# A change to a kernel

A Trainium2 kernel in raw Bass. Each change is traced through the code before it is run; then its result is given, and at the end why.

## The inputs

From the reference program:

~~~python
D_MODEL = 1024
BATCH = 1
SEQ = 256
DEPTH = 2
GRID_W = 64
CTX_LEN = 256
N_MOD = 9
NA_HEADS = 8
HEAD_DIM = 64
NA_WIDTH = NA_HEADS * HEAD_DIM
NA_KH = 8
NA_KW = 16
POOL_GROUPS = 4
POOL_CH = 128
POOL_WIDTH = POOL_GROUPS * POOL_CH
POOL_WINDOWS = (2, 4, 8, 16)
MIX_WIDTH = NA_WIDTH + POOL_WIDTH
IN_WIDTH = 3 * NA_WIDTH + POOL_WIDTH
D_FF = 2816
ROPE_THETA = 10000.0
ROPE_PAIRS = HEAD_DIM // 4
RMS_EPS = 1e-6
NEG_INF = -1e30
DEPTH_2 = 4
CHUNK = 64
N_MIXERS = 3
N_GLA = (DEPTH_2 + 2) // 3
N_MLA = (DEPTH_2 + 1) // 3
N_CONV = DEPTH_2 // 3
ALPHA = (2 * DEPTH_2) ** 0.25
BETA = (8 * DEPTH_2) ** -0.25
LN_EPS = 1e-5
PLE_DIM = 256
D_FF_2 = 4 * D_MODEL
MAX_OFFSET = 4096
GLA_HEADS = 4
GLA_DK = D_MODEL // 2 // GLA_HEADS
GLA_DV = D_MODEL // GLA_HEADS
GLA_GATE_RANK = 16
GLA_TAU = 16.0
GLA_HK = GLA_HEADS * GLA_DK
GLA_HV = GLA_HEADS * GLA_DV
GLA_SPLITS = [GLA_HK, 2 * GLA_HK, 2 * GLA_HK + GLA_HV, 2 * GLA_HK + GLA_HV + D_MODEL]
MLA_HEADS = 8
MLA_NOPE = 128
def setup_inputs(seed=0):
    out = dict(first_inputs(seed))
    for name, value in second_inputs(seed + 1).items():
        if name != "x":
            out[name + "_2"] = value
    return out
def setup_inputs(seed=0):
    import zlib
    import numpy as np
    out = dict(_drawn_inputs(seed))
    spreads = {}
    factors = {'b_mod': 3.867,
     'na_rpb': 8.0,
     'pool_scale': 3.437,
     'gla_b_gate_2': 7.887,
     'gla_norm_g_2': 8.0,
     'mla_q_norm_2': 8.0,
     'mla_kv_norm_2': 8.0}
    for name, (base, spread) in spreads.items():
        noise = np.random.default_rng([zlib.crc32(name.encode()), seed]).standard_normal(out[name].shape)
        drawn = base * np.exp(spread * noise) if base else spread * noise
        out[name] = __import__('jax').numpy.asarray(drawn.astype(out[name].dtype))
    for name, factor in factors.items():
        out[name] = (out[name] * factor).astype(out[name].dtype)
    return out
~~~

## The kernel

This version passes the check below. Parts that the changes do not touch are left out, as marked.

~~~python
from contextlib import ExitStack
import numpy as np
import concourse.bass as bass
from concourse import mybir
F32 = mybir.dt.float32
F32R = mybir.dt.float32r
I32 = mybir.dt.int32
ALU = mybir.AluOpType
ACT = mybir.ActivationFunctionType
AX = mybir.AxisListType
P = 128
D = 1024
DK = D // P
T = 256
TT = 2 * T
# ... lines 16 to 19 left out
FT = D_FF // P
GRID_W = 64
ROWS = T // GRID_W
NA_HEADS, HEAD_DIM, NA_KH, NA_KW = 8, 64, 8, 16
# ... lines 24 to 28 left out
CHUNK = 64
GLA_HEADS, GLA_DK, GLA_DV, GLA_RANK, GLA_TAU = 4, 128, 256, 16, 16.0
# ... lines 31 to 34 left out
RAW, CUT = 4, 2
# ... lines 36 to 42 left out
        self.sem, self.n = sem, 0
# ... lines 44 to 46 left out
class Place:
    def __init__(self):
        self.slot, self.side, self.tables, self.mod_layer, self.mod_slot = 0, 0, 0, 0, 0
        self.a_ready = None
# ... lines 51 to 56 stand in the diff
    "hi_ready",
    "slot_used",
# ... lines 59 to 83 left out
class Signals:
    def __init__(self, sems):
# ... lines 86 to 105 left out
        self.inverted = Signal(sems["inverted"])
# ... lines 107 to 162 left out
COL = {}
# ... lines 164 to 166 left out
def build(nc, A, out, upto=99):
    with ExitStack() as ctx:
        def sb(name, shape, dt=F32, scope=ctx):
            return scope.enter_context(nc.sbuf_tensor(name, shape, dt))
# ... lines 171 to 183 left out
        tmp_g = sb("tmp_g", [P, 2, TT])
        tmp_y = sb("tmp_y", [P, 2, TT])
        r_tmp = sb("r_tmp", [P, TT])
        rows_mod = r_tmp[:, :].rearrange("p (b c) -> p b c", c=SC)
        rows_first = tmp_y[:, 0, :].rearrange("p (b c) -> p b c", c=SC)
        m_raw = sb("m_raw", [P, 2, 4, SC])
        mod = sb("mod", [P, DEPTH * N_MOD * DK * 2])
# ... lines 191 to 196 stand in the diff
        stat = sb("stat", [P, 24])
        banks = ctx.enter_context(nc.psum_tensor("bank", [P, 8, 512], F32))
        bank = [banks[:, i, :] for i in range(8)]
# ... lines 200 to 216 left out
        with ExitStack() as h:
# ... lines 218 to 220 left out
            bias = sb("bias", [P, 2, NA_HEADS, T], F32, h)
# ... lines 222 to 252 left out
        with ExitStack() as h:
# ... lines 254 to 259 left out
            c_in = sb("c_in", [P, 4, T], F32, h)
# ... lines 261 to 276 left out
        rpb_pad = nc.dram_tensor("rpb_pad", [DEPTH, NA_HEADS * (2 * NA_KH - 1), 127], F32)
# ... lines 278 to 287 left out
        def walk(who, e):
# ... lines 289 to 319 left out
            def load(n, i, step, src, kt=DK, width=SC, view=None):
                if not sp:
                    return
                dst = w_raw[:, n % RAW, 0:kt, 0:width] if view is None else view(w_raw[:, n % RAW, :, :])
# ... lines 324 to 384 left out
            def mod_rows(i, j, per):
# ... lines 386 to 389 left out
                for half in range(2):
# ... lines 391 to 395 left out
                    if pe:
# ... lines 397 to 402 left out
                        src = m_raw[:, half, :, :] if own >= 0 else m_first[:, 2 * count + half, :, :]
# ... lines 404 to 411 left out
            def mod_turn(i, j, per):
# ... lines 413 to 421 left out
                if act:
                    e.wait_ge(S.mod_turned.sem, val(count + 1, i, per))
                    for m in range(2):
                        e.activation(part(mod[:], 2 * (t + m), i, 4 * per, 2), b[:, 2 * m:2 * m + 2], ACT.Identity,
                                     bias=part(cols[:], COL["b_mod"] + t + m, i, 2 * per, 1)).then_inc(S.mod_done.sem, 1)
# ... lines 427 to 515 left out
            def gate_up(w, t0, pairs, n, mod_per):
# ... lines 517 to 527 left out
                def body(i, p0, per):
                    for p in range(p0, p0 + per):
                        first = ready if p == 0 and i is None else None
                        s = base.slot + p * each - 1
                        for half in range(2):
# ... lines 533 to 547 left out
                            if act and half == 0:
                                for m in range(2):
                                    e.wait_ge(S.slot_used.sem, val(2 * s + m + 1, i, 2 * step))
                                    e.wait_ge(S.dve_evicted.sem, val(base.d + 2 * p - 1 + m, i, 2 * per))
                                    e.activation(tmp_g[:, m, 0:n], bank[m][:, 0:n], ACT.Silu).then_inc(S.act_evicted.sem, 1)
# ... lines 553 to 571 left out
            def to_z(n, add=False):
                def evict(i, p, per, used, b, ms):
                    for m in ms:
                        dst = part(z_f, (2 * p + m) * TT, i, 2 * per * TT, n)
                        if act and not add:
                            e.wait_ge(S.slot_used.sem, used(m))
                            e.activation(dst, b[m][:, 0:n], ACT.Copy).then_inc(S.act_evicted.sem, 1)
                        if dve and add:
                            e.wait_ge(S.slot_used.sem, used(m))
                            e.tensor_tensor(dst, dst, b[m][:, 0:n], ALU.add).then_inc(S.dve_evicted.sem, 1)
                return evict
            def copy_to(flat, width, n, scale=1.0, func=ACT.Copy):
                def evict(i, p, per, used, b, ms):
                    if act:
                        for m in ms:
                            e.wait_ge(S.slot_used.sem, used(m))
                            e.activation(part(flat, (2 * p + m) * width, i, 2 * per * width, n), b[m][:, 0:n],
                                         func, scale=scale).then_inc(S.act_evicted.sem, 1)
# ... lines 590 to 592 left out
            def token_major(w, first_col, slots, n, dst, between=None):
# ... lines 594 to 601 left out
                for s in range(slots):
# ... lines 603 to 618 left out
                    if dve:
                        e.wait_ge(S.slot_used.sem, 2 * nn + 2)
                        for t in range(tb):
                            e.tensor_copy(dst(t, s), bank[(s + turn) % 2 * tb + t][:, 0:SC]).then_inc(S.dve_evicted.sem, 1)
                    S.dve_evicted.n += tb
# ... lines 624 to 629 stand in the diff
                        if k >= 2:
                            e.wait_ge(S.pe.sem, S.pe.n if after_pairs and k % 2 == 0 else S.pe.n - 1)
                        if ready:
                            e.wait_ge(ready[0].sem, ready[1])
                        e.activation(tmp_g[:, k % 2, 0:n], src(k), ACT.Square).then_inc(S.act.sem, 1)
                    S.act.n += 1
                if pe:
                    if square or not ready:
# ... lines 638 to 645 stand in the diff
                if square:
                    if act:
# ... lines 648 to 650 left out
                        e.activation(pair, src(slice(k, k + 2)), ACT.Square).then_inc(S.act.sem, 1)
                    S.act.n += 1
                if dve:
                    if square:
# ... lines 655 to 659 left out
                    x, y = (pair[:, 0, :], pair[:, 1, :]) if square else (src(k), src(k + 1))
                    e.tensor_tensor(pair[:, 0, :], x, y, ALU.add).then_inc(S.dve.sem, 1)
# ... lines 662 to 668 stand in the diff
                    column_sum(src, k, tiles, n, square)
            def z_sums(n, by, square):
                base = by.n
                def sums(p):
                    if 2 * p + 2 < DK:
                        pair_sum(lambda k: z[:, k, 0:n], 2 * p, n, square, (by, base + 2 * p + 2))
                        return
# ... lines 676 to 701 stand in the diff
                else:
# ... lines 703 to 709 stand in the diff
                elif act or dve:
# ... lines 711 to 715 left out
                tiles = [(k, s, c) for k in range(DK) for s, c in streams(n)]
                lag = len(tiles) // DK + 1
                scaled, done = {}, {}
                for j in range(len(tiles) + lag):
                    if j < len(tiles):
# ... lines 721 to 727 stand in the diff
                            e.activation(a_hi[:, k, c], z[:, k, c], ACT.Identity, bias=shift[:, k, s:s + 1]).then_inc(S.act.sem, 1)
                        S.act.n += 1
                        scaled[j] = S.act.n
                    if j >= lag:
                        k, s, c = tiles[j - lag]
                        if dve:
                            e.wait_ge(S.act.sem, scaled[j - lag])
                            e.scalar_tensor_tensor(out=a_lo[:, k, c], in0=z[:, k, c], scalar=shift[:, k, s:s + 1],
                                                   in1=a_hi[:, k, c].bitcast(F32), op0=ALU.add,
                                                   op1=ALU.subtract).then_inc(S.dve.sem, 1)
                        S.dve.n += 1
                        done[k] = (S.dve, S.dve.n)
                at.a_ready = done
            def post_norm(layer, g_row, chunk, n, times):
                border()
                inverse_root(n, 1.0, 0)
# ... lines 744 to 746 left out
                tiles = [(k, s, c) for k in range(DK) for s, c in streams(n)]
                base = S.dve.n
                for j in range(len(tiles) + 1):
# ... lines 750 to 756 stand in the diff
                        e.tensor_tensor(xt[:, k, c], xt[:, k, c], z[:, k, c], ALU.add).then_inc(S.dve.sem, 1)
                S.dve.n += 2 * len(tiles)
                each = n // T
                at.x_ready = [min(base + 2 * ((k + 1) * each - 1) + 3, S.dve.n) for k in range(DK)]
            def hidden_ready(tiles):
# ... lines 762 to 764 left out
                at.a_ready = {tiles - 2: (S.hidden_lo, n - 1), tiles - 1: (S.hidden_lo, n)}
            def ffn(layer, f, n, mod_a, mod_down, mod_b, mod_down_b=0):
                pre_norm(layer, 4 * f, 6 * f, n, layer == 0 and f == 0)
                parts = [(0, 16), (16, FT - 16)] if n == TT else [(0, FT)]
                w_gu, w_d = A["w_ffn_gate_up"][layer, f], A["w_ffn_down"][layer, f]
                for j, (t0, tiles) in enumerate(parts):
                    gate_up(w_gu, t0, tiles // 2, n, (mod_a, mod_b)[j])
                    hidden_ready(tiles)
                    if dve:
                        e.wait_ge(S.act_evicted.sem, S.act_evicted.n)
# ... lines 775 to 780 stand in the diff
            def attention(pairs, keys, biased, bias, scores, values, p_buf, pt_buf, out_at, finish):
                U = 2 * pairs
                b_sc, b_bi, b_top = S.scored.n, S.biased.n, S.topped.n
                b_exp, b_inv, b_norm = S.exped.n, S.inverted.n, S.normed.n
# ... lines 785 to 792 left out
                def put_scores(u):
                    if u >= 2:
                        e.wait_ge(S.exped.sem, b_exp + u - 1)
                    for m in range(2):
                        parts = scores(u // 2, m, u % 2)
# ... lines 798 to 802 left out
                for t in range(U + 3):
                    if pe:
# ... lines 805 to 815 left out
                        if 0 <= t - 2 < U:
                            u = t - 2
                            pair, q = u // 2, u % 2
                            e.wait_ge(S.turned.sem, b_turn + u + 1)
                            if q == 0 and pair >= 2:
                                e.wait_ge(S.o_lo_done.sem, b_lo + pair - 1)
# ... lines 822 to 827 left out
                    if dve:
                        if t < U:
                            c = 10 + 2 * (t % 2)
                            e.wait_ge(S.scored.sem, b_sc + t + 1)
                            if biased:
                                local = score(t)[:, :, 0:biased]
                                e.tensor_tensor(local, local, bias(t // 2, t % 2), ALU.add).then_inc(S.biased.sem, 1)
                                e.wait_ge(S.biased.sem, b_bi + t + 1)
                            e.tensor_reduce(stat[:, c:c + 2], score(t), AX.X, ALU.max, negate=True).then_inc(S.topped.sem, 1)
                        if 0 <= t - 1 < U:
# ... lines 838 to 840 left out
                            e.reciprocal(stat[:, 18 + c:20 + c], stat[:, 14 + c:16 + c]).then_inc(S.inverted.sem, 1)
                            e.wait_ge(S.inverted.sem, b_inv + u + 1)
# ... lines 843 to 846 left out
                        if t >= 3 and (t - 3) % 2:
                            pair = (t - 3) // 2
                            e.wait_ge(S.o_hi_done.sem, b_hi + pair + 1)
                            e.tensor_tensor(finish(pair, a_lo), o_view(pair, side_by_side), finish(pair, a_hi).bitcast(F32),
                                            ALU.subtract).then_inc(S.o_lo_done.sem, 1)
                    if act:
# ... lines 853 to 862 left out
                        if t >= 3 and (t - 3) % 2:
                            pair = (t - 3) // 2
                            e.wait_ge(S.mixed.sem, b_mix + t - 2)
                            e.activation(finish(pair, a_hi), o_view(pair, side_by_side), ACT.Copy).then_inc(S.o_hi_done.sem, 1)
                        if 0 <= t - 1 < U:
# ... lines 868 to 871 left out
                            e.activation(pt_buf[:, u % 2, :, 0:keys], turned_bank(), ACT.Copy).then_inc(S.turned.sem, 1)
# ... lines 873 to 878 left out
            def o_view(pair, side_by_side):
                if side_by_side:
                    return bank[6 + pair % 2][:, 0:T]
                return bank[6 + pair % 2].rearrange("p (m t) -> p m t", t=T)
            def side_load(dst, src):
                if pool:
                    e.dma_start(dst, src).then_inc(side_sem, 16)
                at.side += 16
            def side_wait():
                e.wait_ge(side_sem, at.side)
# ... lines 889 to 900 stand in the diff
                    at.tables += 16
# ... lines 902 to 931 left out
                if act:
                    e.wait_ge(S.dve.sem, S.dve.n)
                    e.wait_ge(S.pool.sem, S.pool.n)
                    e.activation(c_pad[:, :, 0], vec("c", 0, DK), ACT.Silu).then_inc(S.act.sem, 1)
                    e.activation(c_pad[:, :, 1], vec("c_ctx", 0, DK), ACT.Silu).then_inc(S.act.sem, 1)
# ... lines 937 to 939 left out
            def turn_x():
                if pe:
                    side_wait()
                for j, (k, s) in enumerate((k, s) for k in range(DK) for s in range(2)):
# ... lines 944 to 954 left out
                    if act and s == 1:
                        e.wait_ge(S.pe.sem, S.pe.n)
                        e.activation(xt[:, k, T:TT], bank[j % 4][:, 0:T], ACT.Copy).then_inc(by.sem, 1)
# ... lines 958 to 1012 left out
            def pool_products(layer, n):
                base_p, base_a, base_d = S.pe.n, S.act.n, S.dve.n
                for g in range(4):
                    b = bank[6 + g % 2][:, 0:n]
                    scale = vec("pool_scale", layer * 4 + g)
# ... lines 1018 to 1024 left out
                    if act:
                        e.wait_ge(S.pe.sem, base_p + g + 1)
                        e.activation(a_hi[:, 4 + g, 0:n], b, ACT.Copy, scale=scale).then_inc(S.act.sem, 1)
                    if dve:
                        e.wait_ge(S.act.sem, base_a + g + 1)
                        e.scalar_tensor_tensor(out=a_lo[:, 4 + g, 0:n], in0=b, scalar=scale, in1=a_hi[:, 4 + g, 0:n].bitcast(F32),
                                               op0=ALU.mult, op1=ALU.subtract).then_inc(S.dve.sem, 1)
# ... lines 1032 to 1034 left out
            def mix(layer, last):
# ... lines 1036 to 1044 left out
                for qt in range(2):
                    for half in range(2):
                        qrow = 2 * qt + half
                        for kr in range(ROWS):
                            src = bass.AP(tensor=rpb_pad, offset=(layer * rpb_rows + NA_KH - 1 + kr - qrow) * 127,
                                          ap=[[1, GRID_W], [(2 * NA_KH - 1) * 127, NA_HEADS], [1, GRID_W]])
                            side_load(bias[half * GRID_W:(half + 1) * GRID_W, qt, :, kr * GRID_W:(kr + 1) * GRID_W], src)
                w = A["w_in"][layer]
                qk_f = qk[:].rearrange("p a t -> p (a t)")
                gemm(w, [(0, DK)], 2, 2, a_op(n), copy_to(qk_f, TT, n, HEAD_DIM ** -0.5), S.act_evicted)
                gemm(w, [(0, DK)], 2, 2, a_op(TT), copy_to(qk_f[:, 4 * TT:], TT, TT), S.act_evicted, first_col=NA_WIDTH)
# ... lines 1056 to 1061 stand in the diff
                for j in range(8):
                    c, b = slice(j * 512, j * 512 + 512), bank[4 + j % 2]
# ... lines 1064 to 1088 left out
                attention(NA_HEADS // 2, TT, T, lambda pair, q: bias[:, q, 2 * pair:2 * pair + 2, :],
                          lambda pair, m, q: [(qk[head_rows(m), pair, q * P:q * P + P], qk[head_rows(m), 4 + pair, :])],
                          na_values(0), prob, probT, na_out, lambda pair, buf: buf[:, pair, 0:T])
                if not last:
                    if not pool:
                        border(but=S.pool)
                    attention(NA_HEADS // 2, T, 0, None,
                              lambda pair, m, q: [(qk[head_rows(m), pair, T + q * P:T + q * P + P], qk[head_rows(m), 4 + pair, T:TT])],
                              na_values(2), prob, probT, na_out, lambda pair, buf: buf[:, pair, T:TT])
                if pe:
                    e.wait_ge(S.o_lo_done.sem, S.o_lo_done.n)
                pool_products(layer, n)
# ... lines 1101 to 1106 stand in the diff
                if not pool:
                    border()
# ... lines 1109 to 1111 left out
            def cut_x():
                done = {}
                for k in range(DK):
                    if act:
# ... lines 1116 to 1118 left out
                        e.activation(a_hi[:, k, 0:T], xt[:, k, 0:T], ACT.Copy).then_inc(S.act.sem, 1)
                    S.act.n += 1
                    if dve:
                        e.wait_ge(S.act.sem, S.act.n)
                        e.tensor_tensor(a_lo[:, k, 0:T], xt[:, k, 0:T], a_hi[:, k, 0:T].bitcast(F32), ALU.subtract).then_inc(S.dve.sem, 1)
                    S.dve.n += 1
                    done[k] = (S.dve, S.dve.n)
                at.a_ready = done
            def product_norm(w, kgs, rhs, row):
# ... lines 1128 to 1134 left out
                wm = matrix(w) if sp else None
                tile = lambda t: z[:, t, 0:T]
# ... lines 1137 to 1144 stand in the diff
                    if dve:
                        e.wait_ge(S.slot_used.sem, used)
# ... lines 1147 to 1163 left out
                def shift_pair(p):
                    if dve:
# ... lines 1166 to 1168 left out
                        for t in (2 * p, 2 * p + 1):
                            if p < 3:
                                e.tensor_tensor(tile(t), tile(t), centre, ALU.subtract).then_inc(S.dve.sem, 1)
                            else:
                                e.scalar_tensor_tensor(out=tile(t), in0=xt[:, t, 0:T], scalar=ALPHA, in1=centre, op0=ALU.mult,
                                                       op1=ALU.subtract).then_inc(S.dve.sem, 1)
                    S.dve.n += 2
                    shifted[p] = S.dve.n
                def square_pair(p):
                    if act:
# ... lines 1179 to 1181 left out
                        e.activation(pair_squares(p), z[:, 2 * p:2 * p + 2, 0:T], ACT.Square).then_inc(S.act.sem, 1)
                    S.act.n += 1
                    squared[p] = S.act.n
                def square_last(m):
                    if act:
# ... lines 1187 to 1189 left out
                        e.activation(tmp_g[:, 1, m * T:m * T + T], tile(6 + m), ACT.Square).then_inc(S.act.sem, 1)
# ... lines 1191 to 1196 left out
                    S.dve.n += 1
                    powered[p] = S.dve.n
# ... lines 1199 to 1205 stand in the diff
                        e.wait_ge(S.act.sem, at.projected)
                    total_of(centre_sum, pair_sum(0), S.dve, summed[0], True, True)
                    said.d = S.pe.n
                def totals_early():
                    total_of(power, squares_sum(0), S.dve, powered[0], True)
                    powered[0] = S.pe.n
                    total_of(mean, pair_sum(1), S.dve, summed[1], True)
                def totals_late():
                    total_of(power, squares_sum(1), S.dve, powered[1])
                    total_of(mean, pair_sum(2), S.dve, summed[2])
# ... lines 1216 to 1238 left out
                for p in range(4):
                    b = bank[2 * (p % 2):2 * (p % 2) + 2]
                    for g, (k0, kt) in enumerate(kgs):
# ... lines 1242 to 1260 left out
                        if p == 1 and g == 0:
                            if act:
                                e.wait_ge(S.pe.sem, S.pe.n)
                                e.activation(centre, centre_sum, ACT.Copy, scale=4.0).then_inc(S.act.sem, 1)
# ... lines 1265 to 1283 left out
                        if p < 3:
# ... lines 1285 to 1292 stand in the diff
                square_last(1)
                total_of(mean, tile(7), S.dve_evicted, base + 8, stop=True)
                of_mean = S.pe.n
# ... lines 1296 to 1338 stand in the diff
                            e.wait_ge(S.dve.sem, S.dve.n)
                            e.activation(a_hi[:, k, 0:T], tile(k), ACT.Identity, bias=vec("ln_b_2", row + k)).then_inc(S.act.sem, 1)
# ... lines 1341 to 1357 stand in the diff
                base = Counts(a=S.act_evicted.n, d=S.dve_evicted.n, h=S.hidden_hi.n, l=S.hidden_lo.n)
                def squared_relu(i, p, per, used, b, ms):
                    if act:
                        for m in ms:
                            e.wait_ge(S.slot_used.sem, used(m))
                            e.wait_ge(S.dve_evicted.sem, val(base.d + 2 * p - 1 + m, i, 2 * per))
                            e.activation(tmp_g[:, m, 0:T], b[m][:, 0:T], ACT.Relu).then_inc(S.act_evicted.sem, 1)
                    if dve:
                        for m in ms:
# ... lines 1367 to 1369 left out
                            e.tensor_tensor(tmp_y[:, m, 0:T], tmp_g[:, m, 0:T], tmp_g[:, m, 0:T], ALU.mult).then_inc(S.dve_evicted.sem, 1)
# ... lines 1371 to 1403 left out
            def ple_turn():
                base_p = S.pe.n
                for k in range(2):
# ... lines 1407 to 1415 left out
                    if act:
                        e.wait_ge(S.pe.sem, base_p + k + 1)
                        e.activation(p_hi[:, k, :], b, ACT.Copy).then_inc(S.act.sem, 1)
                    S.act.n += 1
                    if dve:
                        e.wait_ge(S.act.sem, S.act.n)
                        e.tensor_tensor(p_lo[:, k, :], b, p_hi[:, k, :].bitcast(F32), ALU.subtract).then_inc(S.dve.sem, 1)
# ... lines 1423 to 1487 left out
            def gla(j, i):
# ... lines 1489 to 1499 left out
                def decays():
# ... lines 1501 to 1520 left out
                    if act:
                        e.wait_ge(S.pe.sem, S.pe.n)
                        for h in range(GLA_HEADS):
                            e.activation(e_l[:, h, :], bank[4 + h % 2][:, (h // 2) * T:(h // 2) * T + T], ACT.Identity,
                                         bias=vec("gla_b_gate_2", j * GLA_HEADS + h)).then_inc(S.act.sem, 1)
# ... lines 1526 to 1566 left out
                     between=steps)
# ... lines 1568 to 1573 stand in the diff
                        for h in range(GLA_HEADS):
                            col = (c // 2 * GLA_HEADS + h) * CHUNK
# ... lines 1576 to 1583 left out
                if act:
                    e.wait_ge(S.pe.sem, S.pe.n)
                    for b in range(2):
                        e.activation(k_tok[:, b, :, :].rearrange("p h d -> p (h d)"), bank[4 + b][:, :], ACT.Copy).then_inc(S.act.sem, 1)
# ... lines 1588 to 1599 left out
                for c in range(4):
                    rows, tok = slice((c % 2) * CHUNK, (c % 2 + 1) * CHUNK), slice(c * CHUNK, (c + 1) * CHUNK)
                    if pe:
                        e.wait_ge(S.dve.sem, S.dve.n)
                        e.wait_ge(S.act.sem, S.act.n)
                        for h in range(GLA_HEADS):
                            for et in range(2):
                                dst = bank[h][:, et * T + c * CHUNK:et * T + (c + 1) * CHUNK]
# ... lines 1608 to 1631 left out
                for h in range(GLA_HEADS):
                    if act:
                        if h >= 2:
                            e.wait_ge(S.pe.sem, base_p + h - 1)
                        e.activation(tmp_g[:, h % 2, :], bank[h][:, :], ACT.Square).then_inc(S.act.sem, 1)
# ... lines 1637 to 1644 left out
                if act:
                    e.wait_ge(S.pe.sem, S.pe.n)
                    for b in range(2):
                        e.activation(flat(e_neg)[:, b * TT:b * TT + TT], bank[6 + b][:, :], ACT.Sqrt, bias=stat[:, 0:1],
                                     scale=D / GLA_DV).then_inc(S.act.sem, 1)
                S.act.n += 2
                rooted = S.act.n
                ple_project(i, (4, 5, 6, 7), (4, S.act, rooted))
                gated = {}
                for b in range(2):
                    if dve:
                        e.wait_ge(S.act.sem, rooted - 1 + b)
                        inv = flat(e_neg)[:, b * TT:b * TT + TT]
                        e.reciprocal(inv, inv).then_inc(S.dve.sem, 1)
# ... lines 1659 to 1680 left out
            def mla_angles():
# ... lines 1682 to 1684 left out
                for dst, quarter in ((cos_m, 0.25), (sin_m, 0.0)):
# ... lines 1686 to 1695 left out
                    one("act", lambda: e.activation(dst[:, :], r, ACT.Sin))
                one("dve", lambda: e.tensor_scalar(sin_m[:, :], sin_m[:, :], freq[:, 1:2], None, ALU.mult))
            def mla(j, i):
# ... lines 1699 to 1701 left out
                pos = A["positions_2"]
# ... lines 1703 to 1708 stand in the diff
                ple_turn()
# ... lines 1710 to 1715 left out
                if act:
                    e.wait_ge(S.slot_used.sem, 2 * at.slot)
                    e.activation(kr[64:128, 0, :], bank[4][64:128, 0:T], ACT.Copy).then_inc(S.act.sem, 1)
                    e.activation(kr[64:96, 1, :], bank[4][96:128, 0:T], ACT.Copy).then_inc(S.act.sem, 1)
                    e.activation(kr[96:128, 1, :], bank[4][64:96, 0:T], ACT.Copy).then_inc(S.act.sem, 1)
                S.act.n += 3
                e_border()
                for c, name in enumerate(("mla_q_norm_2", "mla_kv_norm_2")):
                    if pe or act:
                        e.wait_ge(S.dve.sem, S.dve.n)
                    column_sums(lambda k: c_in[:, 2 * c + k, :], 2, T, True)
                    inverse_root(T, D / 256, 0)
                    if c == 0:
                        ple_project(i, (0, 1, 2, 3))
                    if dve:
                        e.wait_ge(S.dve.sem, S.dve.n)
# ... lines 1732 to 1738 stand in the diff
                            e.wait_ge(S.dve.sem, S.dve.n)
                            e.activation(a_hi[:, k, 0:T], c_in[:, k, :], ACT.Copy).then_inc(S.act.sem, 1)
                        S.act.n += 1
                        if dve:
                            e.wait_ge(S.act.sem, S.act.n)
                            e.tensor_tensor(a_lo[:, k, 0:T], c_in[:, k, :], a_hi[:, k, 0:T].bitcast(F32), ALU.subtract).then_inc(S.dve.sem, 1)
# ... lines 1745 to 1758 left out
                for half in range(2):
                    tiles, b0 = [], 4 * half
# ... lines 1761 to 1766 left out
                    for h in range(4):
                        hh, b = half * 4 + h, bank[b0 + h]
                        if act:
                            e.wait_ge(S.slot_used.sem, 2 * at.slot)
                            e.activation(qn[:, hh, :], b[:, 0:T], ACT.Copy, scale=MLA_SCALE).then_inc(S.act.sem, 1)
                            e.activation(qr[64:128, hh, :], b[64:128, T:TT], ACT.Copy, scale=MLA_SCALE).then_inc(S.act.sem, 1)
# ... lines 1773 to 1776 left out
                        S.act.n += 2
# ... lines 1778 to 1783 stand in the diff
                    tiles = [(bank[b0 + h // 2][:, h % 2 * T:h % 2 * T + T], lambda hi, lo, k, h=h: (
                        hi[:, k, h * 256:h * 256 + P], lo[:, k, h * 256:h * 256 + P],
                        a_hi[:, 2 + k, 0:T], a_lo[:, 2 + k, 0:T])) for h in range(4)]
                    tiles += [(bank[b0 + 2 + t][:, h * P:h * P + P], lambda hi, lo, k, t=t, h=h: (
# ... lines 1788 to 1792 left out
                    wide_slot(wkv[:, :, half * D:(half + 1) * D], 2, D, tiles)
                    for x in range(2):
                        if act:
                            e.wait_ge(S.slot_used.sem, 2 * at.slot)
                            e.activation(kn[:, half * 4 + 2 * x:half * 4 + 2 * x + 2, :],
                                         bank[b0 + x][:, :].rearrange("p (m t) -> p m t", t=T), ACT.Copy).then_inc(S.act.sem, 1)
# ... lines 1799 to 1881 left out
            def network():
# ... lines 1883 to 1889 stand in the diff
                if pool or act or dve:
# ... lines 1891 to 1951 left out
~~~

## The check

Each version is built for the chip and then run in the instruction-level simulator with its race detector on. The run must end, and the outputs must be finite and agree with the reference within bounds. A version can fail by a data race, a semaphore race, a deadlock, NaN or inf, wrong values, a read of memory that it has not written, or a refusal by the build. The simulator fills memory that was never written with NaN and refuses most reads of bytes that still belong to an earlier tile. The race detector takes semaphore waits and drains, with what follows from them, as order. Queue order serves between TensorE's matmuls and transposes, except in the row-tile case below; on another engine it does not order a compute instruction's write after an earlier compute instruction's read, whatever the distance. It also counts as data races, when nothing orders them, two engines on one PSUM bank and 32-partition quadrant, reads included; two matmuls from different row tiles of one tiling mode into one bank and quadrant; and two Pool instructions in which different Q7 cores both read or both write the same 16 partitions, the cores being counted from each operand's start partition. A wait on an engine's compute instruction covers its earlier compute instructions. Most reads of SBUF or PSUM bytes last written under another tensor's name are refused, padding included.

## Change 1, to the kernel above

~~~diff
--- before.py
+++ after.py
@@ -51,6 +51,7 @@
         self.x_ready = None
         self.rows = None
         self.lag = (0, 0)
+        self.root = None
         self.turned, self.projected, self.project_slot, self.project_banks = 0, 0, 0, ()
 SIGNALS = (
     "lo_ready",
@@ -191,6 +192,7 @@
         cols = sb("cols", [P, N_COLS])
         eye = sb("eye", [P, P])
         ones = sb("ones", [P, P])
+        picks = sb("picks", [P, 4, P])
         fac = sb("fac", [P, DK, 2])
         c_pad = sb("c_pad", [P, DK, P // 4])
         mod_sum = sb("mod_sum", [P, 2])
@@ -624,6 +626,16 @@
                     at.slot += 1
                     if between:
                         next(between, None)
+            def group_sums(dst, src, n, start, stop):
+                w = n // 4
+                for g in range(4):
+                    mm = e.matmul(dst[32 * g:32 * g + 32, 0:w], ones[:, 0:32], src[:, g * w:g * w + w], start=start, stop=stop)
+                mm.then_inc(S.pe.sem, 1)
+            def spread(dst, small, n):
+                w = n // 4
+                for g in range(4):
+                    mm = e.matmul(dst[:, g * w:g * w + w], picks[:, g, :], small[:, 0:w], start=True, stop=True)
+                mm.then_inc(S.pe.sem, 1)
             def column_sum(src, k, tiles, n, square, ready=None, after_pairs=False):
                 if square:
                     if act:
@@ -638,8 +650,7 @@
                         e.wait_ge(S.act.sem, S.act.n)
                     else:
                         e.wait_ge(ready[0].sem, ready[1])
-                    e.matmul(bank[6][:, 0:n], ones[:, :], tmp_g[:, k % 2, 0:n] if square else src(k),
-                             start=k == 0, stop=k == tiles - 1).then_inc(S.pe.sem, 1)
+                    group_sums(bank[6], tmp_g[:, k % 2, 0:n] if square else src(k), n, k == 0, k == tiles - 1)
                 S.pe.n += 1
             def pair_sum(src, k, n, square, ready):
                 pair = tmp_g[:, :, 0:n]
@@ -662,7 +673,7 @@
                 S.dve.n += 1
                 if pe:
                     e.wait_ge(S.dve.sem, S.dve.n)
-                    e.matmul(bank[6][:, 0:n], ones[:, :], pair[:, 0, :], start=k == 0, stop=False).then_inc(S.pe.sem, 1)
+                    group_sums(bank[6], pair[:, 0, :], n, k == 0, False)
                 S.pe.n += 1
             def column_sums(src, tiles, n, square):
                 for k in range(tiles):
@@ -676,26 +687,37 @@
                     for m in range(2):
                         column_sum(lambda k: z[:, k, 0:n], 2 * p + m, DK, n, square, (by, base + 2 * p + m + 1), True)
                 return sums
-            def inverse_root(n, scale, eps):
+            def inverse_root(n, scale, eps, to=7):
+                small = r_tmp[:, 0:n // 4]
                 if act:
                     e.wait_ge(S.pe.sem, S.pe.n)
-                    e.activation(r_tmp[:, 0:n], bank[6][:, 0:n], ACT.Sqrt, bias=stat[:, eps:eps + 1], scale=scale).then_inc(S.act.sem, 1)
+                    e.activation(small, bank[6][:, 0:n // 4], ACT.Sqrt, bias=stat[:, eps:eps + 1], scale=scale).then_inc(S.act.sem, 1)
                 S.act.n += 1
                 if dve:
                     e.wait_ge(S.act.sem, S.act.n)
-                    e.reciprocal(r_tmp[:, 0:n], r_tmp[:, 0:n]).then_inc(S.dve.sem, 1)
+                    e.reciprocal(small, small).then_inc(S.dve.sem, 1)
                 S.dve.n += 1
+                if pe:
+                    e.wait_ge(S.dve.sem, S.dve.n)
+                    spread(bank[to], small, n)
+                S.pe.n += 1
+                if dve:
+                    e.wait_ge(S.pe.sem, S.pe.n)
+                at.root = bank[to]
             def vec(name, row, n=1):
                 return cols[:, COL[name] + row:COL[name] + row + n]
             def streams(n):
                 return [(s, slice(s * T, s * T + T)) for s in range(n // T)]
+            def fetch_table(func):
+                if act:
+                    e.activation(stat[:, 2:3], stat[:, 8:9], func)
             def factor(layer, g_row, chunk, add, times):
                 if dve:
                     g = vec("norm_g", (layer * 6 + g_row) * DK, DK).unsqueeze(2).to_broadcast([P, DK, 2])
                     e.scalar_tensor_tensor(out=fac[:, :, :], in0=mod_vec(layer, chunk), scalar=add if add else times,
                                            in1=g, op0=ALU.add if add else ALU.mult, op1=ALU.mult).then_inc(S.dve.sem, 1)
                 S.dve.n += 1
-            def pre_sums(n):
+            def pre_sums(n, to=7):
                 if at.x_ready:
                     for k in range(DK):
                         column_sum(lambda k: xt[:, k, 0:n], k, DK, n, True, (S.dve, at.x_ready[k]))
@@ -703,7 +725,7 @@
                     border()
                     column_sums(lambda k: xt[:, k, 0:n], DK, n, True)
                 at.x_ready = None
-                inverse_root(n, 1.0, 0)
+                inverse_root(n, 1.0, 0, to)
             def pre_norm(layer, g_row, chunk, n, summed=False):
                 if not summed:
                     pre_sums(n)
@@ -721,7 +743,7 @@
                         k, s, c = tiles[j]
                         if dve:
                             e.scalar_tensor_tensor(out=z[:, k, c], in0=xt[:, k, c], scalar=fac[:, k, s:s + 1],
-                                                   in1=r_tmp[:, c], op0=ALU.mult, op1=ALU.mult).then_inc(S.dve.sem, 1)
+                                                   in1=at.root[:, c], op0=ALU.mult, op1=ALU.mult).then_inc(S.dve.sem, 1)
                         S.dve.n += 1
                         if act:
                             e.wait_ge(S.dve.sem, S.dve.n)
@@ -750,7 +772,7 @@
                     if dve and j < len(tiles):
                         k, s, c = tiles[j]
                         e.scalar_tensor_tensor(out=z[:, k, c], in0=z[:, k, c], scalar=fac[:, k, s:s + 1],
-                                               in1=r_tmp[:, c], op0=ALU.mult, op1=ALU.mult).then_inc(S.dve.sem, 1)
+                                               in1=at.root[:, c], op0=ALU.mult, op1=ALU.mult).then_inc(S.dve.sem, 1)
                     if dve and j:
                         k, s, c = tiles[j - 1]
                         e.wait_ge(S.dve.sem, base + max(2 * j - 2, 1))
@@ -775,6 +797,8 @@
                     kgs = [(k, min(DK, tiles - k)) for k in range(0, tiles, DK)]
                     rhs = (lambda k: (h_hi_f[:, k * n:k * n + n], h_lo_f[:, k * n:k * n + n]))
                     by = S.dve_evicted if j else S.act_evicted
+                    if j == len(parts) - 1:
+                        fetch_table(ACT.Sqrt)
                     gemm(w_d[t0 * P:(t0 + tiles) * P, :], kgs, 4, 4, rhs, to_z(n, add=j > 0), by, mod_per=mod_down_b if j else mod_down,
                          sums=z_sums(n, by, True) if j == len(parts) - 1 else None)
                 post_norm(layer, 4 * f + 1, 6 * f + 2, n, 0.5)
@@ -889,12 +913,17 @@
             def begin():
                 if pool:
                     e.memset(ones[:, :], 1.0 / D).then_inc(S.pool.sem, 1)
+                    e.memset(picks[:, :, :], 0.0).then_inc(S.pool.sem, 1)
+                    e.wait_ge(S.pool.sem, 2)
+                    for g in range(4):
+                        e.memset(picks[32 * g:32 * g + 1, g, :], 1.0).then_inc(S.pool.sem, 1)
+                    e.wait_ge(S.pool.sem, 6)
                     e.memset(stat[:, 0:1], RMS_EPS).then_inc(S.pool.sem, 1)
                     e.memset(stat[:, 1:2], LN_EPS).then_inc(S.pool.sem, 1)
                     e.memset(stat[:, 8:9], 1.0).then_inc(S.pool.sem, 1)
                     e.memset(zero_pad[:, :], 0.0).then_inc(S.pool.sem, 1)
                     e.memset(c_pad[:, :, :], 0.0).then_inc(S.pool.sem, 1)
-                S.pool.n += 6
+                S.pool.n += 11
                 def table_load(dst, src):
                     if act:
                         e.dma_start(dst, src).then_inc(table_sem, 16)
@@ -1056,6 +1085,7 @@
                 gemm(w, [(0, DK)], 2, 2, a_op(n), copy_to(ut[:].rearrange("p a t -> p (a t)"), TT, n), S.act_evicted,
                      first_col=3 * NA_WIDTH)
                 pool_windows(n)
+                fetch_table(ACT.Exp)
                 token_major(w, 2 * NA_WIDTH, 2, TT, lambda t, s: v_na[:, t, s * SC:(s + 1) * SC])
                 flat = bias[:, :, :, :].rearrange("p q h c -> p (q h c)")
                 base_p, base_d = S.pe.n, S.dve.n
@@ -1101,6 +1131,7 @@
                 e_border()
                 if last:
                     shift_by(T_SHIFT[0])
+                fetch_table(ACT.Sqrt)
                 gemm(A["w_out"][layer], [(0, DK)], 4, 4, a_op(n), to_z(n), S.act_evicted, sums=z_sums(n, S.act_evicted, True))
                 post_norm(layer, 3, 5, n, 1.0)
             def e_border():
@@ -1137,8 +1168,9 @@
                 pair_sum = lambda p: tmp_y[:, p % 2, 0:T]
                 pair_squares = lambda p: tmp_g[:, p % 2, :].rearrange("p (m t) -> p m t", t=T)
                 squares_sum = lambda p: r_tmp[:, T:TT] if p == 1 else tmp_g[:, 0, 0:T]
-                centre, centre_sum, mean, power = tmp_y[:, 0, T:TT], bank[5][:, 0:T], bank[6][:, 0:T], bank[7][:, 0:T]
-                mean_2 = tmp_y[:, 1, T:TT]
+                centre, centre_sum, mean, power = tmp_y[:, 0, T:TT], bank[5][:, 0:T], bank[6], bank[7]
+                far, root, quarter = bank[5][:, 0:T], bank[4][:, 0:T], T // 4
+                mean_s, mean_2, small = (tmp_y[:, 1, T:T + quarter], tmp_y[:, 1, T + quarter:T + 2 * quarter], r_tmp[:, 0:quarter])
                 summed, shifted, squared, powered = {}, {}, {}, {}
                 said = Counts(a=0, d=0)
                 def evict(t, b, used):
@@ -1199,7 +1231,10 @@
                 def total_of(dst, src, by, count, start=False, stop=False):
                     if pe:
                         e.wait_ge(by.sem, count)
-                        e.matmul(dst, ones[:, :], src, start=start, stop=stop).then_inc(S.pe.sem, 1)
+                        if dst is centre_sum:
+                            e.matmul(dst, ones[:, :], src, start=start, stop=stop).then_inc(S.pe.sem, 1)
+                        else:
+                            group_sums(dst, src, T, start, stop)
                     S.pe.n += 1
                 def centre_of_first():
                     if pe:
@@ -1285,8 +1320,8 @@
                             ahead(n, None, 0, (1,))
                         if p in (1, 2):
                             square_pair(p)
-                        if p == 2 and act:
-                            e.activation(stat[:, 2:3], stat[:, 1:2], ACT.Sqrt)
+                        if p == 2:
+                            fetch_table(ACT.Sqrt)
                 last_slot = at.slot + 4 * each - 1
                 at.slot += 4 * each
                 S.dve_evicted.n += 8
@@ -1296,43 +1331,52 @@
                 total_of(power, tmp_g[:, 1, T:TT], S.act, squared[4], stop=True)
                 if act:
                     e.wait_ge(S.pe.sem, of_mean)
+                    e.activation(mean_s, mean[:, 0:quarter], ACT.Copy).then_inc(S.act.sem, 1)
+                S.act.n += 1
+                if pe:
+                    e.wait_ge(S.act.sem, S.act.n)
                     e.wait_ge(S.dve.sem, shifted[3])
-                    e.activation(centre, mean, ACT.Copy).then_inc(S.act.sem, 1)
-                    e.activation(mean_2, mean, ACT.Square).then_inc(S.act.sem, 1)
-                S.act.n += 2
+                    spread(far, mean_s, T)
+                S.pe.n += 1
+                far_done = S.pe.n
                 def centre_tile(k):
                     if dve:
-                        e.tensor_tensor(tile(k), tile(k), centre, ALU.subtract).then_inc(S.dve.sem, 1)
+                        e.tensor_tensor(tile(k), tile(k), far, ALU.subtract).then_inc(S.dve.sem, 1)
                     S.dve.n += 1
+                    centred[k] = S.dve.n
                 if dve:
-                    e.wait_ge(S.act.sem, S.act.n - 1)
+                    e.wait_ge(S.act.sem, S.act.n)
+                    e.tensor_tensor(mean_2, mean_s, mean_s, ALU.mult).then_inc(S.dve.sem, 1)
+                    e.wait_ge(S.pe.sem, far_done - 1)
+                    e.wait_ge(S.dve.sem, S.dve.n + 1)
+                    e.tensor_tensor(small, power[:, 0:quarter], mean_2, ALU.subtract).then_inc(S.dve.sem, 1)
+                S.dve.n += 2
+                if act:
+                    e.wait_ge(S.dve.sem, S.dve.n)
+                    e.activation(small, small, ACT.Sqrt, bias=stat[:, 1:2]).then_inc(S.act.sem, 1)
+                S.act.n += 1
+                if dve:
+                    e.wait_ge(S.act.sem, S.act.n)
+                    e.reciprocal(small, small).then_inc(S.dve.sem, 1)
+                S.dve.n += 1
+                if pe:
+                    e.wait_ge(S.dve.sem, S.dve.n)
+                    spread(root, small, T)
+                S.pe.n += 1
+                rooted = S.pe.n
+                centred, scaled, done = {}, {}, {}
+                if dve:
+                    e.wait_ge(S.pe.sem, far_done)
                     e.wait_ge(S.dve_evicted.sem, base + 8)
-                    e.wait_ge(S.dve.sem, S.dve.n)
                 centre_tile(0)
                 centre_tile(1)
                 if dve:
-                    e.wait_ge(S.pe.sem, S.pe.n)
-                    e.wait_ge(S.act.sem, S.act.n)
-                    e.tensor_tensor(r_tmp[:, 0:T], power, mean_2, ALU.subtract).then_inc(S.dve.sem, 1)
-                S.dve.n += 1
-                if act:
-                    e.wait_ge(S.dve.sem, S.dve.n)
-                    e.activation(r_tmp[:, 0:T], r_tmp[:, 0:T], ACT.Sqrt, bias=stat[:, 1:2]).then_inc(S.act.sem, 1)
-                S.act.n += 1
-                centre_tile(2)
-                centre_tile(3)
-                if dve:
-                    e.wait_ge(S.act.sem, S.act.n)
-                    e.reciprocal(r_tmp[:, 0:T], r_tmp[:, 0:T]).then_inc(S.dve.sem, 1)
-                S.dve.n += 1
-                inverted = S.dve.n
-                centred = {}
-                scaled, done = {}, {}
-                for k in range(DK + 2):
+                    e.wait_ge(S.pe.sem, rooted)
+                for k in range(DK + 1):
                     if k < DK:
                         if dve:
-                            e.wait_ge(S.dve.sem, centred.get(k, inverted))
-                            e.scalar_tensor_tensor(out=tile(k), in0=tile(k), scalar=vec("ln_g_2", row + k), in1=r_tmp[:, 0:T],
+                            e.wait_ge(S.dve.sem, centred[k])
+                            e.scalar_tensor_tensor(out=tile(k), in0=tile(k), scalar=vec("ln_g_2", row + k), in1=root,
                                                    op0=ALU.mult, op1=ALU.mult).then_inc(S.dve.sem, 1)
                         S.dve.n += 1
                         if act:
@@ -1341,17 +1385,16 @@
                             e.activation(xt[:, k, 0:T], tile(k), ACT.Identity, bias=vec("ln_b_2", row + k)).then_inc(S.act.sem, 1)
                         S.act.n += 2
                         scaled[k] = S.act.n - 1
-                        if k < 4:
-                            centre_tile(k + 4)
-                            centred[k + 4] = S.dve.n
-                    if k >= 2:
-                        m = k - 2
+                    if k:
+                        m = k - 1
                         if dve:
                             e.wait_ge(S.act.sem, scaled[m])
                             e.scalar_tensor_tensor(out=a_lo[:, m, 0:T], in0=tile(m), scalar=vec("ln_b_2", row + m),
                                                    in1=a_hi[:, m, 0:T].bitcast(F32), op0=ALU.add, op1=ALU.subtract).then_inc(S.dve.sem, 1)
                         S.dve.n += 1
                         done[m] = (S.dve, S.dve.n)
+                    if k + 2 < DK:
+                        centre_tile(k + 2)
                 at.a_ready = done
                 ahead(last_slot, None, 0, (1,))
             def mlp(i):
@@ -1568,6 +1611,7 @@
                 for _ in steps:
                     pass
                 e_border()
+                fetch_table(ACT.Sqrt)
                 if pe:
                     for c in range(4):
                         rows, tok = slice((c % 2) * CHUNK, (c % 2 + 1) * CHUNK), slice(c * CHUNK, (c + 1) * CHUNK)
@@ -1703,6 +1747,7 @@
                 side_load(pos_i[:, :], bass.AP(tensor=pos.tensor, offset=pos.offset, ap=[[0, P], [1, T]]))
                 side_load(freq[:, :], C["mla_freq"][:])
                 side_load(mask_m[:, :, :], C["mla_mask"][:])
+                fetch_table(ACT.Sqrt)
                 w = A["mla_w_in_2"][j]
                 flat = lambda t: t[:].rearrange("p a t -> p (a t)")
                 gemm(w, [(0, DK)], 2, 2, a_op(T), copy_to(flat(c_in), T, T), S.act_evicted)
@@ -1732,7 +1777,7 @@
                     for t in range(2):
                         k = 2 * c + t
                         if dve:
-                            e.scalar_tensor_tensor(out=c_in[:, k, :], in0=c_in[:, k, :], scalar=vec(name, t), in1=r_tmp[:, 0:T],
+                            e.scalar_tensor_tensor(out=c_in[:, k, :], in0=c_in[:, k, :], scalar=vec(name, t), in1=at.root[:, 0:T],
                                                    op0=ALU.mult, op1=ALU.mult).then_inc(S.dve.sem, 1)
                         S.dve.n += 1
                         if act:
@@ -1778,6 +1823,7 @@
                         S.dve.n += 2
                     read.append((S.act.n, S.dve.n))
                 mla_angles()
+                fetch_table(ACT.Exp)
                 wkv = matrix(A["mla_w_ukv_2"][j])
                 for half in range(2):
                     b0 = 4 * half
@@ -1883,7 +1929,7 @@
                 yield begin()
                 turn_x()
                 pad_bias()
-                pre_sums(TT)
+                pre_sums(TT, 6)
                 mods(1, 4)
                 mods(1, 4)
                 at.rows = rows_mod
~~~

### Trace

1. Hunks in order.
- `Place` gains `root`. New SBUF tensor `picks` [P, 4, P], 2048 bytes per partition.
- New `group_sums` (four 32-column matmuls, one `S.pe`) and `spread` (four one-row selections, one `S.pe`).
- `column_sum` and `pair_sum` now fill `bank[6][:, 0:n/4]`.
- `inverse_root` works on `r_tmp[:, 0:n/4]`, then spreads to bank `to` (7 by default); it adds one `S.pe` and a DVE wait.
- `fetch_table` writes `stat[:, 2:3]` from `stat[:, 8:9]`, with calls in `ffn`, `mix`, `product_norm`, `gla`, `mla`.
- `pre_norm`, `post_norm` and `mla` read `at.root`. `begin` adds five Pool memsets.
- `product_norm`: far mean in bank 5, root in bank 4, small statistics in `tmp_y` and `r_tmp`, a new tile loop.
- `pre_sums(TT, 6)` in `network`.

2. `group_sums` arithmetic. With n=512, w=128: g=0 puts tokens 0..127 in partitions 0..31, and g=3 puts tokens 384..511 in 96..127. All contract 128 rows, so there is one row tile; the column tiles are 0, 32, 64, 96, which the Trainium skill lists as legal start partitions. `start=k == 0` clears bits per bank and written quadrant, so g=1 does not disturb g=0. Only the last matmul increments; matmuls complete in program order, so one count covers four.

3. `spread`. `picks[32*g, g, :]` is 1 and the rest 0, so columns g·w onward receive `small[32*g]` on all 128 partitions. Does each `start=True` erase earlier columns? It clears bits and keeps data, and nothing accumulates afterwards, so no. Could NaN times 0 enter? `small` is written on all partitions from a bank written in all four quadrants. Closed.

4. `begin`. Increments: ones 1, picks 1, four rows, three stat columns, `zero_pad`, `c_pad` = 11, matching `S.pool.n += 11`. A single-row memset at partition 32 runs on a core counted from its start, so not on the core that the whole-tensor memset, which starts at partition 0, uses there; `wait_ge(S.pool.sem, 2)` and `wait_ge(S.pool.sem, 6)` separate both sides. The four rows fall in different 16-partition groups. The waits need every earlier increment, so no subset can meet them. PE's first `spread` waits on DVE, which waited on ACT, which had passed `e.wait_ge(S.pool.sem, S.pool.n)`.

5. `inverse_root` ordering. ACT reads bank 6 after `S.pe.n`; DVE inverts; PE waits for that; DVE waits for the spread. For `to=6` PE overwrites the bank only after ACT's read is covered through DVE. For bank 7, earlier ACT reads precede ACT's Sqrt and earlier DVE reads precede the reciprocal, so PE's wait covers both. A later write of `r_tmp` (`rows_mod`) against PE's read of `small`: DVE has waited for PE, ACT waits for DVE before `a_hi`, and the next `inverse_root` waits for PE.

6. Can PE overwrite the root while DVE still scales? After `post_norm`, `pre_sums` writes bank 6 while DVE reads bank 7; the next spread waits for the reciprocal behind those reads. Attention and `pool_products` write banks 6 and 7 after gemms that need every `a_lo` tile, each behind its z scaling. The initial case keeps the root in bank 6 across `mods(1, 4)`; the banks of `mod_rows` are left out, so that part stays open.

7. `column_sum` recycling: ACT waits `S.pe.n - 1` at k≥2, or the full `S.pe.n` at even k with `after_pairs`. `group_sums` still adds one count, so at k=2 it means sum 0 has finished. The spread's extra count falls outside the loop and is mirrored by `S.pe.n += 1`.

8. `fetch_table` has no increment. Column 8 holds 1.0, which is legal for Sqrt and Exp, and is written by Pool before ACT's first activation. Two calls write column 2; incremented ACT instructions and cross-engine waits lie between them, and a wait on a later ACT instruction covers the earlier one. No printed line reads column 2.

9. `product_norm` counts. Let `of_mean` = M. Power total is M+1, far M+2 = `far_done`, root M+3. DVE's `far_done - 1` is therefore power. `S.dve.n + 1` is `mean_2`, complete before `small`. ACT's mean copy waits on M; its dropped `shifted[3]` wait guarded `centre`, which it no longer writes. PE still takes `shifted[3]`, and its wait on `mean_s` covers ACT's old bank 5 reads.

10. Bank 4 before the root: ACT evictions there precede the small Sqrt, which leads through the reciprocal to PE; DVE reads precede the reciprocal. Free on entry. Operands: each DVE instruction that reads `far`, `power` or `root` has one PSUM tensor.

11. Tile loop. Tiles 0 and 1 are centred first. k=0 scales 0 and centres 2; k=3 scales 3, subtracts 2, centres 5; k=5 centres 7; k=8 only subtracts 7. Each scale waits `centred[k]`. Was the removed self-wait needed for shifted tiles? The wait before `small` exceeds all their counts, and `dve_evicted >= base + 8` covers evictions. ACT's squares of tiles precede the Sqrt that DVE waited for; PE's read of `tile(7)` precedes `far_done`. `a_lo` reads `tile(m)` after `scaled[m]`, which follows the scale. No cycle: PE, ACT and DVE hand over in the same order.

12. Root in bank 4 after the loop is read until tile 7. Per-k `a_ready` lets PE start the next product early, so a first product into bank 4 would race. `mla` runs a gemm before its bank 4 use, and a complete product needs all eight tiles. The bank choice in `gemm` and the start of `gla` are left out, so no fault can be asserted.

13. `mla`: `inverse_root(T, D / 256, 0)` gives w=64; c=1 first waits `S.dve.n`, which follows DVE's reads of bank 7 for c=0. `ple_project` uses banks 0 to 3 there. Later bank 7 writes follow the `a_hi`/`a_lo` cuts.

14. Space grows by 2 KiB; the total cannot be formed.

15. Weighing: no printed line fails. The riskiest access is DVE's PSUM root reads in banks 4 and 7 against later PE writes; `done[m] = (S.dve, S.dve.n)` closes it wherever a full product comes first. The forecast is that the version passes, with unseen bank choices as the remaining risk.

Verdict before the run: it passes the check (chance of passing: 75 in 100).

### Result

The version passed the check. It also gave the right result on a Trainium2 chip.

## Why change 1 passed

A near version failed with a data race:

~~~text
RaceCondition: Serialization hazard (Pool instruction with Q7 core 0 writing SBUF partitions 32-47 then Pool instruction with Q7 core 2 writing SBUF partitions 32-47): the earlier instruction is Pool instruction #8 and engine Pool is only synchronized with Pool instructions through #6 when the current instruction issues; two Q7 cores both reading, or both writing, the same 16 SBUF partitions at the same time can corrupt data and hang the Pool engine (seen on trn2 hardware). Make the Pool engine wait for the earlier instruction's completion before it issues the current one.
Earlier instruction:
[cut]
~~~

From that version to this one:

~~~diff
--- before.py
+++ after.py
@@ -918,4 +918,5 @@
                     for g in range(4):
                         e.memset(picks[32 * g:32 * g + 1, g, :], 1.0).then_inc(S.pool.sem, 1)
+                    e.wait_ge(S.pool.sem, 6)
                     e.memset(stat[:, 0:1], RMS_EPS).then_inc(S.pool.sem, 1)
                     e.memset(stat[:, 1:2], LN_EPS).then_inc(S.pool.sem, 1)
~~~

The easiest place to break was the new Pool sequence in `begin`. A row memset such as `picks[32 * g:32 * g + 1, g, :]` starts at partition 32, 64 or 96 for g = 1, 2 and 3, and the Q7 cores are counted from that start, so for g=1 core 0 writes partitions 32-47. A full-height memset starts at partition 0, so there core 2 writes 32-47. Both write the same 16 partitions, and different columns do not help: the check's rule concerns two cores on one partition group.

There are two boundaries. Before the rows, `e.wait_ge(S.pool.sem, 2)` covers the full-height memsets of `ones` and `picks`. After them, `e.wait_ge(S.pool.sem, 6)` covers 2 + 4 increments, before `e.memset(stat[:, 0:1], RMS_EPS)` writes all partitions again.

The near version lacks only that second wait. Its message names core 0 and then core 2 writing partitions 32-47, and says that Pool is synchronized only through #6 while the earlier instruction is #8. The pair is likely the g=1 row memset followed by the `stat[:, 0:1]` memset; the cut message does not print the operands. The rule comes from the check and the message, which adds that the hazard was seen on trn2 hardware.

The trace in hindsight. Step 4 decided it: it counted 11 increments, took cores from each operand's start and named both waits, on "both sides". Step 15 ranked the PSUM root reads as riskiest instead, so the decisive place was closed but not singled out. Step 12 holds as far as the printed lines go: `mla` does run `gemm` before `kr` is read from `bank[4]`, but the order against the next bank 4 write rests on bank choices left out. Steps 6 and 12 left those banks open; the pass settles them for the simulated run, and the separate chip run gave the right result. Step 14's growth is 4 x 128 x 4 = 2048 bytes, as stated.

To carry over. When a change adds Pool memsets on single rows that start off partition 0, check for a Pool semaphore wait or an explicit Pool drain on both sides, because full-height neighbours put different Q7 cores on the same 16 partitions even where the columns differ.
